# A change to a kernel

A Trainium2 kernel in Tile for eight cores. Each change is traced through the code before it is run; then its result is given, and at the end why.

## The inputs

From the reference program:

~~~python
D_MODEL = 1024
BATCH = 1
SEQ = 256
DEPTH = 2
CHUNK = 64
HEAD_DIM = 64
EPS = 1e-6
ATTN_HEADS = 8
ATTN_WIDTH = ATTN_HEADS * HEAD_DIM
LEFT_CHUNKS = 8
BAND_CHUNKS = LEFT_CHUNKS + 1
BAND_LEN = BAND_CHUNKS * CHUNK
MAX_REL = 128
REL_TABLE = MAX_REL + CHUNK
SSM_WIDTH = D_MODEL // 4
SSM_GROUP = 16
SSM_GROUPS = SSM_WIDTH // SSM_GROUP
SSM_STATE = 64
DT_MIN = 1e-3
DT_MAX = 1e-1
RET_HEADS = 4
RET_WIDTH = RET_HEADS * HEAD_DIM
ROPE_BASE = 10000.0
MIX_WIDTH = ATTN_WIDTH + SSM_WIDTH + RET_WIDTH
IN_WIDTH = 3 * ATTN_WIDTH + SSM_WIDTH + 4 * RET_WIDTH
N_GROUPS = 4
EXPERTS_PER_GROUP = 8
N_EXPERTS = N_GROUPS * EXPERTS_PER_GROUP
TOP_K = 2
EXPERT_FF = 256
kernel_name = "hybrid_streaming_encoder_hmoe"
~~~

The reference program's inputs, by name, type and shape, before any split over the cores:

~~~text
x: bfloat16 [1, 256, 1024]
c: bfloat16 [1, 1024]
norm1_g: bfloat16 [2, 1024]
norm2_g: bfloat16 [2, 1024]
w_ada: bfloat16 [2, 1024, 6144]
b_ada: bfloat16 [2, 6144]
w_in: bfloat16 [2, 1024, 2816]
attn_rel_bias: bfloat16 [2, 8, 192]
ssm_a_re: bfloat16 [2, 16, 64]
ssm_a_im: bfloat16 [2, 16, 64]
ssm_log_dt: bfloat16 [2, 16]
ssm_b_re: bfloat16 [2, 16, 64, 16]
ssm_b_im: bfloat16 [2, 16, 64, 16]
ssm_c_re: bfloat16 [2, 16, 16, 64]
ssm_c_im: bfloat16 [2, 16, 16, 64]
ssm_d: bfloat16 [2, 256]
ssm_w_glu: bfloat16 [2, 256, 256]
ssm_b_glu: bfloat16 [2, 256]
ret_gn_g: bfloat16 [2, 256]
w_out: bfloat16 [2, 1024, 1024]
moe_w_group: bfloat16 [2, 1024, 4]
moe_b_group: bfloat16 [2, 4]
moe_w_expert: bfloat16 [2, 1024, 32]
moe_b_expert: bfloat16 [2, 32]
moe_w_gate: bfloat16 [2, 32, 1024, 256]
moe_w_up: bfloat16 [2, 32, 1024, 256]
moe_w_down: bfloat16 [2, 32, 256, 1024]
final_g: bfloat16 [1024]
~~~

## The kernel

This version passes the check below. Parts that the changes do not touch are left out, as marked.

~~~python
import math
import numpy as np
import ml_dtypes
import concourse.bass as bass
from concourse import mybir
BF = mybir.dt.bfloat16
F32 = mybir.dt.float32
I32 = mybir.dt.int32
E = mybir.EngineType
A = mybir.ActivationFunctionType
O = mybir.AluOpType
X = mybir.AxisListType.X
# ... lines 13 to 15 left out
MAGIC = 12582912.0
C1 = 6.28125
C2 = 2.0 * math.pi - C1
# ... lines 19 to 38 left out
def _tables():
    bf = ml_dtypes.bfloat16
    ident = np.eye(128, dtype=np.float32)
    anti = ident[::-1].copy()
    ones = np.full((128, 128), 1.0 / 1024.0, np.float32)
# ... lines 44 to 67 left out
    lg = np.log1p(-np.exp2(-5.0 - np.arange(4)))
    dec = np.zeros((4, 128, 384), np.float32)
    for h in range(4):
        for j in range(128):
            for n in range(384):
                i, jj = (n, j) if n < 256 else (n - 128, j + 128)
                if i >= jj:
                    dec[h, j, n] = math.exp(lg[h] * (i - jj)) / 8.0
    return cst, sel.reshape(4, 512).astype(bf), dec.astype(bf)
def kernel(tc, ins, outs):
# ... lines 78 to 85 left out
    V, S, G, PE, SP = nc.vector, nc.scalar, nc.gpsimd, nc.tensor, nc.sync
    sync = mybir.DependencyInfo(mybir.DependencyClass.Sync, mybir.DependencyReason.DATA)
    def tt(o, a, b, op, e=None):
        return (e or V).tensor_tensor(out=o, in0=a, in1=b, op=op)
    def ts(o, a, s1, op0, s2=None, op1=None, e=None):
        kw = {} if op1 is None else dict(op1=op1)
        return (e or V).tensor_scalar(out=o, in0=a, scalar1=s1, scalar2=s2, op0=op0, **kw)
    def stt(o, a, s, b, op0, op1):
        return V.scalar_tensor_tensor(out=o, in0=a, scalar=s, in1=b, op0=op0, op1=op1)
# ... lines 95 to 99 left out
    ):
        def ps(dt=F32, name="ps"):
            return pm.tile([128, 512 if dt == F32 else 1024], dt, name=name, tag="ps")
# ... lines 103 to 106 left out
        h2k = [[kp.tile([128, 2, 512], BF, name=f"h2k{l}{j}") for j in range(2)] for l in range(2)]
        msk = [kp.tile([128, 2, 4], BF, name=f"msk{l}") for l in range(2)]
        cwk = [kp.tile([128, 2, 4], BF, name=f"cwk{l}") for l in range(2)]
        mrv = [[kp.tile([128, 8, 64], BF, name=f"mrv{l}{j}") for j in range(4)] for l in range(2)]
        hT1 = [[kp.tile([128, 4, 256], BF, name=f"hT1_{l}{j}") for j in range(2)] for l in range(2)]
        fin = [kp.tile([128, 2, 256], BF, name=f"fin{j}") for j in range(4)]
        shared = [t[:] for t in modp + yta + yts + ytr + sum(h2k, []) + msk + cwk + sum(mrv, []) + hT1[0] + hT1[1] + fin]
        with tc.collective(replica_groups=RG, shared_outs=shared, sems=len(shared)) as cc:
            nsem = [0]
            def xchg(dst, src, **kw):
                sem = cc.sems[nsem[0]]
                nsem[0] += 1
                inc = cc.remote_dma_broadcast_einops(dst, src, remote_sem=sem, **kw)
                cc.wait_inc(sem, inc, acquire=[dst])
            paced = []
            WINDOW = 4
            def pload(o, i):
                d = SP.dma_start(out=o, in_=i)
                if len(paced) >= WINDOW:
                    tc.add_manual_dep(d.ins, paced[-WINDOW].ins.name, sync, reason="pace")
                paced.append(d)
                return d
            ccol = kp.tile([128, 1], BF, name="ccol")
            SP.dma_start(out=ccol[:], in_=ins["c"][:, :].rearrange("o p -> p o"))
            wada = kp.tile([128, 6144], BF, name="wada", tag="wada")
            SP.dma_start(out=wada[:, 0:2048], in_=ins["w_ada"][0, :, 0:2048])
            xown = kp.tile([32, 1024], BF, name="xown")
            cst = kp.tile([128, 2304], BF, name="cst")
            SP.dma_start(out=cst[:, 0:256], in_=cst_d[:, 0:256])
            SP.dma_start(out=xown[:], in_=ins["x"][0, bass.ds(pid * 32, 32), :])
            rb = kp.tile([2, 192], BF, name="rb")
            bgl = kp.tile([1, 2, 256], BF, name="bgl")
            are = kp.tile([128, 2], BF, name="are")
            aim = kp.tile([128, 2], BF, name="aim")
            ldt = kp.tile([128, 2], BF, name="ldt")
            for g in range(2):
                G.dma_start(out=ldt[g * 64:(g + 1) * 64, :],
                            in_=bass.AP(ins["ssm_log_dt"][:, :].tensor, g, [[0, 64], [2, 2]]))
            G.dma_start(out=are[:], in_=ins["ssm_a_re"][:, :, :].rearrange("l g p -> (g p) l"))
            G.dma_start(out=aim[:], in_=ins["ssm_a_im"][:, :, :].rearrange("l g p -> (g p) l"))
# ... lines 147 to 152 stand in the diff
            onesrow = kp.tile([1, 32], BF, name="onesrow")
            V.memset(onesrow[:], 1.0)
            bbs = [kp.tile([128, 2, 32], BF, name=f"bb{l}") for l in range(2)]
            for l in range(2):
                V.memset(bbs[l][:], 0.0)
            cb = kp.tile([32, 2, 2, 128], BF, name="cb")
            V.memset(cb[:], 0.0)
            ident, ones = cst[:, 0:128], cst[:, 128:256]
# ... lines 161 to 180 left out
            plain = lambda o, i: SP.dma_start(out=o, in_=i)
            load_win(0, plain, range(2))
            rowsA = kp.tile([96, 128], BF, name="rowsA")
            SP.dma_start(out=rowsA[:], in_=ins["b_ada"][:, :].rearrange("l (j p) -> (l j) p", p=128))
            rowsB = kp.tile([40, 128], BF, name="rowsB")
            SP.dma_start(out=rowsB[0:16, :], in_=ins["norm1_g"][:, :].rearrange("l (j p) -> (l j) p", p=128))
            SP.dma_start(out=rowsB[16:32, :], in_=ins["norm2_g"][:, :].rearrange("l (j p) -> (l j) p", p=128))
            SP.dma_start(out=rowsB[32:40, :], in_=ins["final_g"][:].rearrange("(j p) -> j p", p=128))
            SP.dma_start(out=rb[:], in_=ins["attn_rel_bias"][:, :, :].rearrange("l h n -> (l h) n"))
# ... lines 190 to 193 left out
            dec = kp.tile([128, 384], BF, name="dec")
            gng = kp.tile([128, 2, 32], BF, name="gng")
            gnh = kp.tile([128, 2, 32], F32, name="gnh")
            mod = kp.tile([128, 96], F32, name="mod")
            bada = kp.tile([128, 96], F32, name="bada")
            gvec = kp.tile([128, 40], F32, name="gvec")
            scal = kp.tile([128, 4, 8], F32, name="scal")
# ... lines 201 to 206 stand in the diff
                    PE.matmul(p[:, j:j + 1], lhsT=w[:, (c0 % 48 + j) * 128:(c0 % 48 + j + 1) * 128],
                              rhs=cond[:], start=True, stop=True)
                m = kp.tile([128, n], F32, name=f"mods{i}")
                def go():
                    last = V.tensor_copy(m[:], p[:, 0:n])
                    xchg(modp[i][:], m[:], repeat="R p f -> S p R f")
                    return last
# ... lines 214 to 229 stand in the diff
                    S.activation(out=sq[:, 4 * j:4 * j + 4], in_=xT[:, 4 * j:4 * j + 4], func=A.Square)
                    for k in range(4 * j, 4 * j + 4):
                        PE.matmul(p[:, 0:32], lhsT=ones, rhs=sq[:, k, :], start=(k == 0), stop=(k == 7))
                if pre is not None:
                    pre()
                if nwarm:
                    warm(nwarm)
                m = wk.tile([128, 32], F32, name="nms")
                S.activation(out=m[:], in_=p[:, 0:32], func=A.Sqrt, bias=epst[:])
                xs = wk.tile([128, 8, 32], F32, name="nxs")
                r = wk.tile([128, 32], F32, name="nrs")
                rb_ = r[:].unsqueeze(1).to_broadcast([128, 4, 32])
                if r_first:
                    V.reciprocal(out=r[:], in_=m[:])
                    for j in range(2):
                        q = slice(4 * j, 4 * j + 4)
                        mark["x"] = tt(xs[:, q], xT[:, q], rb_, O.mult)
                    V.tensor_copy(rbx[:, 0:127], rb[:, 0:1].to_broadcast([2, 127]))
                    V.tensor_copy(rbx[:, 127:319], rb[:])
                    V.tensor_copy(rbx[:, 319:512], rb[:, 191:192].to_broadcast([2, 193]))
                    SP.dma_start(out=scr[:, :], in_=rbx[:])
                s, sh = scale_shift()
                sb = [s[:, 4 * j:4 * j + 4].unsqueeze(2).to_broadcast([128, 4, 32]) for j in range(2)]
                if not r_first:
                    for j in range(2):
                        q = slice(4 * j, 4 * j + 4)
                        tt(xs[:, q], xT[:, q], sb[j], O.mult)
                    mark["r"] = V.reciprocal(out=r[:], in_=m[:])
                if reload is not None:
                    S.activation(out=dmy[0:1, 1:2], in_=m[0:1, 0:1], func=reload, scale=0.0)
                qs = [slice(4 * j, 4 * j + 4) for j in range(2)]
                xr = [wk.tile([128, 4, 32], F32, name=f"nxr{j}") for j in range(2)]
# ... lines 262 to 277 stand in the diff
                    if l == 0:
                        mod_recv(0, 0, 16)
                    else:
                        mod_recv(2, 48, 16)
                    return make_scale(l, 0)
                h1b = [kp.tile([128, 4, 32], BF, name=f"h1b{l}{j}") for j in range(2)]
                last = norm(xT, ss, [t[:] for t in h1b], nwarm=(20 if l == 0 else 16), r_first=(l == 0), reload=reload, pre=pre)
                for j in range(2):
                    xchg(hT1[l][j][:], h1b[j][:], repeat="R p k t -> S p k (R t)")
                return last
            cosT, ssA, ssB = [], [], []
            def ssm_tables(l, extra=()):
                c2 = kp.tile([128, 512], BF, name=f"cosT{l}")
                s2 = kp.tile([128, 512], BF, name=f"sinA{l}")
                s3 = kp.tile([128, 512], BF, name=f"sinB{l}")
                jobs = [(o, s_, None) for o, s_ in extra] + [(c2[:, 0:256], 0.25, l), (s2[:, 0:256], 0.0, l)]
                fs, ks = [], []
                for i, (o, s_, l_) in enumerate(jobs):
                    n = 2 if l_ is None else 256
                    f = wk.tile([128, n], F32, name=f"scf{n}{i % 2}", tag=f"scf{n}{i % 2}")
                    if l_ is None:
                        ts(f[:], fr[:], s_, O.add)
                    else:
                        ts(f[:], trow, fr[:, l:l + 1], O.mult, s_, O.add)
                    fs.append(f)
                for i, (o, s_, l_) in enumerate(jobs):
                    n = 2 if l_ is None else 256
                    k_ = wk.tile([128, n], F32, name=f"sck{n}{i % 2}", tag=f"sck{n}{i % 2}")
                    ts(k_[:], fs[i][:], MAGIC, O.add, MAGIC, O.subtract)
                    ks.append(k_)
                for f, k_ in zip(fs, ks):
                    tt(f[:], f[:], k_[:], O.subtract)
                for f, (o, s_, l_) in zip(fs, jobs):
                    S.activation(out=o, in_=f[:], func=A.Sin, scale=TWO_PI)
                cosT.append(c2)
                ssA.append(s2)
                ssB.append(s3)
                def fin():
                    G.tensor_copy(c2[:, 256:512], c2[:, 0:256])
                    ts(s2[:, 256:512], s2[:, 0:256], -1.0, O.mult, e=G)
                    G.tensor_copy(s3[:, 0:256], s2[:, 0:256])
                    G.tensor_copy(s3[:, 256:512], s2[:, 0:256])
                return fin
            def ssm_weights(l):
# ... lines 322 to 324 left out
                ts(t1[:], br[:, l], wr[:, l:l + 1], O.mult)
                ts(t2[:], br[:, l], wi[:, l:l + 1], O.mult)
                for g in range(2):
                    q = slice(g * 64, (g + 1) * 64)
                    tt(bb[q, 0, g * 16:(g + 1) * 16], t1[q, 0, :], t2[q, 1, :], O.subtract)
                    tt(bb[q, 1, g * 16:(g + 1) * 16], t1[q, 1, :], t2[q, 0, :], O.add)
            def ssm_weights_t(l):
# ... lines 332 to 334 left out
                for j in range(2):
                    PE.transpose(p[0:32, j * 128:(j + 1) * 128], bb[:, j, :], ident)
# ... lines 337 to 339 left out
                for j in range(2):
                    PE.transpose(p[:, j * 32:(j + 1) * 32], cb[:, l, j, :], ident[0:32, 0:32])
                V.tensor_copy(cT[:, 0, :], p[:, 0:32])
                ts(cT[:, 1, :], p[:, 0:32], -1.0, O.mult)
                ts(cT[:, 2, :], p[:, 32:64], -1.0, O.mult)
                dg = kp.tile([32, 32], BF, name=f"dg{l}")
                ts(dg[:], ident[0:32, 0:32], dd[:, l:l + 1], O.mult)
                return bT, cT, dg
            def attn_bias(l):
# ... lines 349 to 351 left out
                b = kp.tile([128, 512], BF, name=f"bias{l}")
                tt(b[:], p[:], mask, O.add)
                return b
            S.activation(out=dmy[0:1, 0:1], in_=dmy[0:1, 1:2], func=A.Tanh)
            th = kp.tile([128, 1], F32, name="cth")
            S.activation(out=th[:], in_=ccol[:], func=A.Tanh, scale=0.5)
            cf = kp.tile([128, 1], F32, name="cf")
            ts(cf[:], ccol[:], 0.5, O.mult)
            stt(cond[:], th[:], 1.0, cf[:], O.add, O.mult)
            lamr, lami, dt = small("lamr"), small("lami"), small("dt")
# ... lines 362 to 372 stand in the diff
                    d = SP.dma_start(out=o, in_=i)
                    tc.add_manual_dep(d.ins, x.ins.name, sync, reason="behind the exchange")
                return ld
            load_win(0, behind(last), range(2, 5))
            SP.dma_start(out=cst[:, 256:512], in_=cst_d[:, 256:512])
            for j, nm in enumerate(("re", "im")):
                SP.dma_start(out=br[:, :, j, :], in_=ins["ssm_b_" + nm][:, :, :, :].rearrange("l g p c -> (g p) l c"))
            for j, nm in enumerate(("re", "im")):
                for g in range(2):
                    SP.dma_start(out=cb[g * 16:(g + 1) * 16, :, j, g * 64:(g + 1) * 64],
                                in_=ins["ssm_c_" + nm][:, g].rearrange("l c p -> c l p"))
            xT = kp.tile([128, 8, 32], F32, name="xT0")
            p = ps(BF)
            for k in range(8):
                PE.transpose(p[:, k * 32:(k + 1) * 32], xown[:, k * 128:(k + 1) * 128], ident[0:32, 0:32])
            V.tensor_copy(xT[:], p[:, 0:256].rearrange("p (k t) -> p k t", k=8))
            def rows_in():
# ... lines 390 to 408 stand in the diff
            SP.dma_start(out=hk[:], in_=bass.AP(scr[0:2, 0:384].tensor, 0, [[1, 128], [512, 2], [1, 384]]))
            SP.dma_start(out=dd[:], in_=ins["ssm_d"][:, :].rearrange("l p -> p l"))
            SP.dma_start(out=gng[:], in_=bass.AP(ins["ret_gn_g"][:, :].tensor, 0, [[0, 128], [32, 2], [1, 32]]))
            SP.dma_start(out=cst[:, 1152:1792], in_=cst_d[:, 1152:1792])
            SP.dma_start(out=dec[:], in_=dec_d[bass.ds(pid // 2, 1), :, :].rearrange("a p f -> p (a f)"))
            SP.dma_start(out=bgl[:], in_=ins["ssm_b_glu"][:, :].unsqueeze(0))
            SP.dma_start(out=cst[:, 1792:2304], in_=cst_d[:, 1792:2304])
            sn, cs = small("sn"), small("cs")
            ssm_tables(0, [(sn[:], 0.0), (cs[:], 0.25)])()
            S.activation(out=dmy[0:1, 3:4], in_=cs[0:1, 0:1], func=A.Exp, scale=0.0)
            G.tensor_scalar(out=gnh[:], in0=gng[:], scalar1=0.5, scalar2=None, op0=O.mult)
            tt(nr[:], rr[:], cs[:], O.mult)
            tt(ni[:], rr[:], sn[:], O.mult)
            ts(nr[:], nr[:], -1.0, O.add)
            t1_, t2_, t3_ = small("t1_"), small("t2_"), small("t3_")
            tt(t1_[:], ni[:], lami[:], O.mult)
            tt(wr[:], nr[:], lamr[:], O.mult)
            tt(t2_[:], ni[:], lamr[:], O.mult)
            tt(t3_[:], nr[:], lami[:], O.mult)
            tt(wr[:], wr[:], t1_[:], O.add)
            tt(wi[:], t2_[:], t3_[:], O.subtract)
            tt(wr[:], wr[:], den[:], O.mult)
            tt(wi[:], wi[:], den[:], O.mult)
            ssmw, bias = [], []
            wrt = kp.tile([128, 2, 8, 36], BF, name="wrt")
            rbb = kp.tile([1, 2, 36], BF, name="rbb")
            def load_router(l):
                pload(wrt[:, l, :, 0:4], ins["moe_w_group"][l].rearrange("(k p) f -> p k f", p=128))
                pload(wrt[:, l, :, 4:36], ins["moe_w_expert"][l].rearrange("(k p) f -> p k f", p=128))
            def load_wada(l, c0, n, after=None):
                for c in range(c0, c0 + n, 1024):
                    d = pload(wada[:, c:c + 1024], ins["w_ada"][l, :, c:c + 1024])
                    if after is not None:
# ... lines 442 to 453 left out
            def load_moe(l, after=None):
                ws = []
                for e in range(4):
# ... lines 457 to 460 left out
                    for k in (0, 4):
                        d = pload(gu[:, k:k + 4, 0, :], g_[:, k:k + 4, :])
                        if after is not None:
# ... lines 464 to 467 left out
                    ws.append((gu, d_))
# ... lines 469 to 472 left out
            SP.dma_start(out=rbb[:, :, 0:4], in_=ins["moe_b_group"][:, :].unsqueeze(0))
            SP.dma_start(out=rbb[:, :, 4:36], in_=ins["moe_b_expert"][:, :].unsqueeze(0))
            moew = load_moe(0)
            def mixers(l, hT, w, send):
# ... lines 477 to 492 left out
                if l == 0:
                    ssmw.append(ssm_weights_t(0))
                proj(pu, 32, 416, 4)
                if l == 0:
                    bias.append(attn_bias(0))
                bT, cT, dg = ssmw[l]
                u_ = wk.tile([32, 256], BF, name="u_")
                S.copy(out=u_[:], in_=pu[0:32, 0:256])
# ... lines 501 to 512 left out
                S.activation(out=q_[:], in_=pqk[0:64, 0:256], func=A.Copy, scale=0.125)
                b_ = wk.tile([128, 512], BF, name="b_", tag="b_")
                S.copy(out=b_[:], in_=pb[:])
                qr = wk.tile([64, 256], BF, name="qr")
                kr = wk.tile([64, 256], BF, name="kr")
                V.tensor_copy(k_[:], pqk[64:128, 0:256])
                tt(qr[:], r0[0:64, :], r1[0:64, :], O.add)
                tt(kr[:], r0[64:128, :], r1[64:128, :], O.add)
                ptm = ps(name="ptm")
                ptm3 = ptm[:].rearrange("p (i f) -> p i f", i=2)
                def token_major(i):
                    for k in range(8):
# ... lines 525 to 538 stand in the diff
                x0 = wk.tile([128, 512], BF, name="x0", tag="x0")
                x1 = wk.tile([128, 512], BF, name="x1", tag="x1")
                pz = ps(name="pzz")
                tt(z1[:, 256:512], b_[:, 0:256], ssA[l][:, 256:512], O.mult, e=G)
                tt(z0[:], b_[:], cosT[l][:], O.mult)
                tt(z1[:, 0:256], b_[:, 256:512], ssA[l][:, 0:256], O.mult)
                PE.matmul(pz[:, 0:256], lhsT=ident, rhs=z0[:, 0:256], start=True, stop=False)
                PE.matmul(pz[:, 256:512], lhsT=ident, rhs=z0[:, 256:512], start=False, stop=False)
                PE.matmul(pz[:, 0:256], lhsT=ident, rhs=z1[:, 0:256], start=False, stop=False)
                PE.matmul(pz[:, 256:512], lhsT=ident, rhs=z1[:, 256:512], start=False, stop=True)
                token_major(1)
                def scan(j):
                    c = slice(j * 256, (j + 1) * 256)
# ... lines 552 to 569 stand in the diff
                gg = wk.tile([128, 2, 32], F32, name="gg")
                tt(gg[:], vv[:, :, 128:160], gnh[:, l:l + 1, :].to_broadcast([128, 2, 32]), O.mult, e=G)
                tt(gt[:], gt[:], gg[:], O.mult, e=G)
                tt(gt[:], gt[:], gg[:], O.add, e=G)
                pyr = ps(name="pyr")
                PE.matmul(pyr[:, 0:64], lhsT=inn[:, 0:128], rhs=vv[:, 0, 64:128], start=True, stop=True)
                PE.matmul(pyr[:, 64:128], lhsT=inn[:, 128:256], rhs=vv[:, 0, 64:128], start=True, stop=False)
                PE.matmul(pyr[:, 64:128], lhsT=inn[:, 256:384], rhs=vv[:, 1, 64:128], start=False, stop=True)
                mv = wk.tile([128, 2, 2], F32, name="mv")
# ... lines 579 to 598 stand in the diff
                for j in range(1, 3):
                    PE.matmul(ppt[:, j * 128:(j + 1) * 128], lhsT=P_[:, j * 128:(j + 1) * 128], rhs=dgs[:, 1, :],
                              start=True, stop=True)
                py = ps(name="py")
                PE.matmul(py[0:32, 0:256], lhsT=dg[:], rhs=u_[:], start=True, stop=False)
                PE.matmul(py[0:32, 0:256], lhsT=cT[:, 2, :], rhs=x1[:, 0:256], start=False, stop=False)
                PE.matmul(py[0:32, 0:256], lhsT=cT[:, 0, :], rhs=x0[:, 0:256], start=False, stop=False)
                PE.matmul(py[0:32, 0:256], lhsT=cT[:, 2, :], rhs=x0[:, 256:512], start=False, stop=False)
                PE.matmul(py[0:32, 0:256], lhsT=cT[:, 1, :], rhs=x1[:, 256:512], start=False, stop=True)
                PT = wk.tile([128, 384], BF, name="PT")
                S.copy(out=PT[:], in_=ppt[:, 0:384])
                yr = wk.tile([128, 2, 32], F32, name="yr")
                for i in range(2):
                    stt(yr[:, i, :], pyr[:, i * 64:i * 64 + 32], mv[:, i, 0:1], gt[:, i, :], O.subtract, O.mult)
                yg = wk.tile([128, 2, 32], BF, name="yg")
                tt(yg[:], yr[:], rs[:].unsqueeze(2).to_broadcast([128, 2, 32]), O.mult)
# ... lines 615 to 618 left out
                for i in range(2):
                    PE.transpose(pyt[0:32, i * 128:(i + 1) * 128], yg[:, i, :], ident)
                ysT = wk.tile([32, 256], BF, name="ysT")
                S.activation(out=ysT[:], in_=py[0:32, 0:256], func=A.Gelu_apprx_tanh)
                send(1, ysT)
                ya = wk.tile([64, 256], BF, name="ya")
                S.copy(out=ya[:], in_=pya[0:64, 0:256])
# ... lines 626 to 630 left out
            for l in range(2):
                def send(j, src):
                    dst, h = ((yta, 4), (yts, 2), (ytr, 2))[j]
                    xchg(dst[l][:], src[:], rearrange="R (p h) (S t) -> S (R p) h t", sizes=dict(p=16, t=32, h=h))
# ... lines 635 to 639 left out
                def oproj(h, r_, last=False):
                    for m in range(8):
                        PE.matmul(po[:, m * 32:(m + 1) * 32], lhsT=wo[:, h, m * 128:(m + 1) * 128], rhs=r_,
                                  start=first[0], stop=(last and m == 7))
                        first[0] = False
                pg = ps(name="pg")
                for m in range(2):
                    PE.matmul(pg[:, m * 32:(m + 1) * 32], lhsT=bgl[:, l, m::2], rhs=onesrow[:], start=(m == 0), stop=False)
                ysh = wk.tile([128, 2, 32], F32, name="ysh")
                ts(ysh[:], ys[:], 0.5, O.mult)
# ... lines 650 to 656 left out
                S.activation(out=sg[:], in_=pg[:, 0:64], func=A.Tanh, scale=0.5)
                ys2 = wk.tile([128, 2, 32], BF, name="ys2")
                stt(ys2[:], sg[:].rearrange("p (a b) -> p a b", a=2), 1.0, ysh[:], O.add, O.mult)
                S.activation(out=dmy[0:1, 0:1], in_=sg[0:1, 0:1], func=A.Sqrt, scale=0.0)
                for h in range(2):
# ... lines 662 to 669 stand in the diff
                    g1 = mod[:, l * 48 + 16 + 4 * j: l * 48 + 20 + 4 * j].unsqueeze(2).to_broadcast([128, 4, 32])
# ... lines 671 to 718 stand in the diff
                PE.matmul(pp[:, 4:8], lhsT=full, rhs=msk[l][:, 0, :], start=False, stop=False)
                PE.matmul(pp[:, 8:12], lhsT=full, rhs=msk[l][:, 0, :], start=False, stop=False)
                PE.matmul(pp[:, 8:12], lhsT=full, rhs=msk[l][:, 1, :], start=False, stop=True)
                warm(6)
                sl = wk.tile([128, 8], F32, name="sl")
                tt(sl[:], pp[:, 0:8], mk8, O.mult)
                oh = wk.tile([128, 2, 4, CAP], BF, name="oh")
                for h in range(2):
                    tt(oh[:, h], slot.rearrange("p (e c) -> p e c", e=4),
                       sl[:, h * 4:h * 4 + 4].unsqueeze(2).to_broadcast([128, 4, CAP]), O.is_equal)
                ov = wk.tile([128, 1], F32, name="ov")
# ... lines 730 to 743 stand in the diff
                        for k in range(2 * j, 2 * j + 2):
                            PE.matmul(pgt[j][:, (k % 2) * 256:(k % 2 + 1) * 256],
                                      lhsT=h2k[l][k // 4][:, h, (k % 4) * 128:(k % 4 + 1) * 128],
                                      rhs=oh[:, h].rearrange("p e c -> p (e c)"),
                                      start=(h == 0 and k % 2 == 0), stop=(h == 1 and k % 2 == 1))
                hc = [wk.tile([128, 2, 256], BF, name=f"hc{j}", tag=("b_", "z0", "z1", "z")[j]) for j in range(4)]
                for j in range(4):
# ... lines 751 to 753 left out
                    else:
                        S.copy(out=o, in_=i_)
# ... lines 756 to 762 left out
                def scatter_matrix():
                    for h in range(2):
                        tt(woh[:, h], oh[:, h], cwk[l][:, h, :].unsqueeze(2).to_broadcast([128, 4, CAP]), O.mult, e=G)
# ... lines 766 to 768 left out
                    for a in range(2):
                        for h in range(2):
                            PE.transpose(pot[:, (a * 2 + h) * 128:(a * 2 + h + 1) * 128],
                                         woh[:, h, 2 * a:2 * a + 2, :].rearrange("p e c -> p (e c)"), ident)
                    for a in range(2):
                        S.copy(out=ohT[:, a, :].rearrange("p (s h q) -> p h s q", s=8, h=2),
                               in_=pot[:, a * 256:(a + 1) * 256].rearrange("p (h s q) -> p h s q", h=2, s=8))
                def gate_up(e):
# ... lines 777 to 786 left out
                    S.activation(out=a0[:], in_=pgu[:, 0:128], func=A.Silu)
# ... lines 788 to 797 left out
                def y_evac(py2, a):
                    y_ = [wk.tile([128, 512], BF, name=f"yy{a}{n}", tag=("x0", "x1", "scf2560", "sck2560")[a * 2 + n]) for n in range(2)]
                    V.tensor_copy(y_[0][:], py2[0][:])
                    S.copy(out=y_[1][:], in_=py2[1][:])
# ... lines 802 to 808 left out
                def overflow(es, acc):
                    ovw = wk.tile([128, 2, 4], F32, name="ovw")
                    ts(ovw[:].rearrange("p h e -> p (h e)"), sl[:], float(CAP) + 0.5, O.is_gt)
                    tt(ovw[:], ovw[:], cwk[l][:], O.mult)
                    if es[0] == 0:
                        for a in range(2):
                            pz = ps(BF, name="pz")
                            for k in range(4):
                                for h in range(2):
                                    PE.transpose(pz[:, (k * 2 + h) * 128:(k * 2 + h + 1) * 128],
                                                 h2k[l][a][:, h, k * 128:(k + 1) * 128], ident)
# ... lines 820 to 846 left out
                if l == 0:
                    ssmw.append(ssm_weights_t(1))
                    bias.append(attn_bias(1))
# ... lines 850 to 865 left out
                for j in range(4):
                    msrc = wk.tile([128, 2, 8, 32], BF, name=f"msrc{j}", tag=f"msrc{j % 2}", bufs=2)
                    for k in range(2):
                        m = 2 * j + k
                        src = acc[j][:, k * 256:(k + 1) * 256].rearrange("p (s t) -> p s t", s=8)
                        if j % 2 == 0:
                            ts(msrc[:, k], src, mod[:, g2o + m:g2o + m + 1], O.mult)
                        else:
                            last = S.activation(out=msrc[:, k], in_=src, func=A.Copy, scale=mod[:, g2o + m:g2o + m + 1])
                    xchg(mrv[l][j][:].rearrange("p r (k t) -> p r k t", k=2), msrc[:], rearrange="R p k S t -> S p R k t")
                if l == 0:
                    go()
                    def pl2(o, i):
                        d = pload(o, i)
                        tc.add_manual_dep(d.ins, last.ins.name, sync, reason="behind the exchange")
                    load_win(1, pl2, range(5, 9))
                    load_wada(1, 2048, 2048)
                S.activation(out=dmy[0:1, 2:3], in_=msrc[0:1, 1, 0, 0:1], func=A.Sqrt, scale=0.0)
                for j in range(2):
                    pz = ps(name="pz")
                    for i in range(2):
                        for r in range(8):
                            PE.matmul(pz[:, i * 64:(i + 1) * 64], lhsT=ident, rhs=mrv[l][2 * j + i][:, r, :],
                                      start=(i == 0 and r == 0), stop=(i == 1 and r == 7))
                    tt(xT2[:, 4 * j:4 * j + 4, :], pz[:, 0:128].rearrange("p (k t) -> p k t", k=4), xT1[:, 4 * j:4 * j + 4, :], O.add)
                xT = xT2
                if l == 0:
                    send_h1(1, xT)
# ... lines 894 to 897 left out
            sq = wk.tile([128, 8, 32], BF, name="nsq")
            yb = kp.tile([128, 8, 32], BF, name="yb")
            pn = ps(name="pn")
            pys = [ps(BF, name=f"pys{j}") for j in range(2)]
            for j in range(2):
                q = slice(4 * j, 4 * j + 4)
                S.activation(out=sq[:, q], in_=xT[:, q], func=A.Square)
                tt(yb[:, q], xT[:, q], gvec[:, 32 + 4 * j:36 + 4 * j].unsqueeze(2).to_broadcast([128, 4, 32]), O.mult)
                for k in range(4 * j, 4 * j + 4):
                    PE.matmul(pn[0:32, 0:1], lhsT=sq[:, k, :], rhs=ones[:, 0:1], start=(k == 0), stop=(k == 7))
                for k in range(4):
                    PE.transpose(pys[j][0:32, k * 128:(k + 1) * 128], yb[:, 4 * j + k, :], ident)
            rf = wk.tile([32, 2], F32, name="rf")
            S.activation(out=rf[:, 0:1], in_=pn[0:32, 0:1], func=A.Sqrt, bias=epst[0:32, :])
            V.reciprocal(out=rf[:, 1:2], in_=rf[:, 0:1])
            yo = [kp.tile([32, 256], BF, name=f"yo{j}") for j in range(4)]
            for j in (0, 2, 1, 3):
                src = pys[j // 2][0:32, (j % 2) * 256:(j % 2 + 1) * 256]
                if j < 2:
                    ts(yo[j][:], src, rf[:, 1:2], O.mult)
                else:
# ... lines 919 to 922 stand in the diff
~~~

## The check

Each version is built for the chip and then run in the instruction-level simulator with its race detector on. The run must end, and the outputs must be finite and agree with the reference within bounds. A version can fail by a data race, a semaphore race, a deadlock, NaN or inf, wrong values, a read of memory that it has not written, or a refusal by the build. The simulator fills memory that was never written with NaN and refuses most reads of bytes that still belong to an earlier tile. Tile gives a tile its slot at its first write; tiles of one tag take their slots in the order in which the code first writes them, while other ready work may be reordered; a deadlock over slots is found when the kernel is built. The race detector takes semaphore waits and drains, with what follows from them, as order. Queue order serves between TensorE's matmuls and transposes, except in the row-tile case below; on another engine it does not order a compute instruction's write after an earlier compute instruction's read, whatever the distance. It also counts as data races, when nothing orders them, two engines on one PSUM bank and 32-partition quadrant, reads included; two matmuls from different row tiles of one tiling mode into one bank and quadrant; and two Pool instructions in which different Q7 cores both read or both write the same 16 partitions, the cores being counted from each operand's start partition. A wait on an engine's compute instruction covers its earlier compute instructions. Most reads of SBUF or PSUM bytes last written under another tensor's name are refused, padding included.

## Change 1, to the kernel above

~~~diff
--- before.py
+++ after.py
@@ -147,6 +147,8 @@
             dmy = kp.tile([128, 4], F32, name="dmy")
             epst = kp.tile([128, 1], F32, name="epst")
             V.memset(dmy[:], 0.0)
+            econ = kp.tile([128, 2], F32, name="econ")
+            G.memset(econ[:], math.e)
             V.memset(epst[:], EPS)
             nhalf = kp.tile([128, 2], F32, name="nhalf")
             V.memset(nhalf[:], -0.5)
@@ -201,6 +203,10 @@
             cond = kp.tile([128, 1], BF, name="cond")
             small = lambda nm: kp.tile([128, 2], F32, name=nm)
             mark = {}
+            fills = []
+            def fill():
+                if fills:
+                    next(fills[0], None)
             def mod_send(i, w, c0, n):
                 p = ps(name="pmod")
                 for j in range(n):
@@ -214,16 +220,19 @@
                 return go
             def mod_recv(i, c0, n):
                 V.tensor_reduce(out=mod[:, c0:c0 + n], in_=modp[i][:].rearrange("p r j -> p j r"), axis=X, op=O.add)
+                fill()
                 tt(mod[:, c0:c0 + n], mod[:, c0:c0 + n], bada[:, c0:c0 + n], O.add)
+                fill()
             def make_scale(l, which):
                 sc = mod[:, l * 48 + which * 24 + 8: l * 48 + which * 24 + 16]
                 stt(scal[:, l * 2 + which, :], sc, 1.0, gvec[:, which * 16 + l * 8: which * 16 + l * 8 + 8], O.add, O.mult)
+                fill()
                 return scal[:, l * 2 + which, :], mod[:, l * 48 + which * 24: l * 48 + which * 24 + 8]
             def warm(n):
                 pw = ps(name="pw")
                 for i in range(n):
                     PE.matmul(pw[:, 0:256], lhsT=ident, rhs=cst[:, 0:256], start=(i == 0), stop=(i == n - 1))
-            def norm(xT, scale_shift, outs_bf, out_f=None, nwarm=0, r_first=False, reload=A.Exp, pre=None):
+            def norm(xT, scale_shift, outs_bf, nwarm=0, r_first=False, reload=A.Exp, pre=None):
                 sq = wk.tile([128, 8, 32], BF, name="nsq")
                 p = ps(name="pn")
                 for j in range(2):
@@ -262,16 +271,13 @@
                 shb = [sh[:, q].unsqueeze(2).to_broadcast([128, 4, 32]) for q in qs]
                 for j in range(2):
                     tt(xr[j][:], xs[:, qs[j]], sb[j] if r_first else rb_, O.mult)
-                if out_f is None:
-                    for j in range(2):
-                        last = tt(outs_bf[j], xr[j][:], shb[j], O.add)
-                    return last
+                    fill()
                 for j in range(2):
                     last = tt(outs_bf[j], xr[j][:], shb[j], O.add)
-                for j in range(2):
-                    tt(xr[j][:], xr[j][:], shb[j], O.add, e=(G if j else V))
-                for j in range(2):
-                    tt(out_f[:, qs[j]], xr[j][:], outs_bf[j], O.subtract, e=(G if j else V))
+                    fill()
+                if fills:
+                    for _ in fills.pop():
+                        pass
                 return last
             def send_h1(l, xT, reload=A.Exp, pre=None):
                 def ss():
@@ -362,11 +368,8 @@
             nr, ni, den, wr, wi, t0 = (small(n) for n in ("nr", "ni", "den", "wr", "wi", "t0"))
             ar, ai, rr, kk, fr = (small(n) for n in ("ar", "ai", "rr", "kk", "fr"))
             go = mod_send(0, wada, 0, 16)
-            S.activation(out=dt[:], in_=ldt[:], func=A.Exp)
-            V.tensor_copy(lamr[:], are[:])
-            tt(ar[:], lamr[:], dt[:], O.mult)
-            S.activation(out=rr[:], in_=ar[:], func=A.Exp)
             S.activation(out=dmy[0:1, 0:1], in_=epst[0:1, 0:1], func=A.Sqrt, scale=0.0)
+            G.tensor_tensor(out=dt[:], in0=econ[:], in1=ldt[:], op=O.pow)
             last = go()
             def behind(x):
                 def ld(o, i):
@@ -390,19 +393,30 @@
                 pT = ps(BF)
                 PE.transpose(pT[:, 0:96], rowsA[:], ident[0:96, 0:96])
                 PE.transpose(pT[:, 96:136], rowsB[:], ident[0:40, 0:40])
+                V.tensor_copy(lamr[:], are[:])
+                tt(ar[:], lamr[:], dt[:], O.mult)
+                G.tensor_tensor(out=rr[:], in0=econ[:], in1=ar[:], op=O.pow)
                 V.tensor_copy(bada[:], pT[:, 0:96])
                 V.tensor_copy(gvec[:], pT[:, 96:136])
+            def fill_ops():
                 V.tensor_copy(lami[:], aim[:])
                 tt(den[:], lamr[:], lamr[:], O.mult)
+                yield
                 tt(ai[:], lami[:], dt[:], O.mult)
+                yield
+                ts(kk[:], ai[:], 1.0 / (2 * math.pi), O.mult)
+                yield
+                ts(kk[:], kk[:], MAGIC, O.add, MAGIC, O.subtract)
                 tt(t0[:], lami[:], lami[:], O.mult)
-                ts(kk[:], ai[:], 1.0 / (2 * math.pi), O.mult)
+                yield
+                stt(fr[:], kk[:], -C1, ai[:], O.mult, O.add)
+                yield
+                stt(fr[:], kk[:], -C2, fr[:], O.mult, O.add)
                 tt(den[:], den[:], t0[:], O.add)
-                ts(kk[:], kk[:], MAGIC, O.add, MAGIC, O.subtract)
+                yield
+                ts(fr[:], fr[:], 1.0 / (2 * math.pi), O.mult)
                 V.reciprocal(out=den[:], in_=den[:])
-                stt(fr[:], kk[:], -C1, ai[:], O.mult, O.add)
-                stt(fr[:], kk[:], -C2, fr[:], O.mult, O.add)
-                ts(fr[:], fr[:], 1.0 / (2 * math.pi), O.mult)
+            fills.append(fill_ops())
             last = send_h1(0, xT, reload=A.Sin, pre=rows_in)
             load_win(0, behind(mark["x"]), range(5, 9))
             SP.dma_start(out=cst[:, 512:1152], in_=cst_d[:, 512:1152])
@@ -525,14 +539,16 @@
                         PE.matmul(ptm[:, i * 256:i * 256 + 160], lhsT=rhs(k)[:, i * 128:(i + 1) * 128],
                                   rhs=w[:, k, 256:416], start=(k == 0), stop=(k == 7))
                 token_major(0)
-                pin = ps(name="pin")
-                PE.matmul(pin[:, 0:256], lhsT=kr[:, 0:128], rhs=qr[:], start=True, stop=True)
-                PE.matmul(pin[:, 256:384], lhsT=kr[:, 128:256], rhs=qr[:, 128:256], start=True, stop=True)
                 pssc = ps(name="psc")
                 PE.matmul(pssc[:, 0:128], lhsT=ident, rhs=bias[l][:, 0:128], start=True, stop=False)
                 PE.matmul(pssc[:, 0:128], lhsT=q_[:, 0:128], rhs=k_[:, 0:128], start=False, stop=True)
                 PE.matmul(pssc[:, 256:512], lhsT=ident, rhs=bias[l][:, 256:512], start=True, stop=False)
                 PE.matmul(pssc[:, 256:512], lhsT=q_[:, 128:256], rhs=k_[:], start=False, stop=True)
+                pin = ps(name="pin")
+                PE.matmul(pin[:, 0:256], lhsT=kr[:, 0:128], rhs=qr[:], start=True, stop=True)
+                PE.matmul(pin[:, 256:384], lhsT=kr[:, 128:256], rhs=qr[:, 128:256], start=True, stop=True)
+                innf = wk.tile([128, 384], BF, name="innf")
+                S.copy(out=innf[:], in_=pin[:, 0:384])
                 z0 = wk.tile([128, 512], BF, name="z0", tag="z0")
                 z1 = wk.tile([128, 512], BF, name="z1", tag="z1")
                 z = wk.tile([128, 512], BF, name="z", tag="z")
@@ -552,18 +568,18 @@
                     V.tensor_tensor_scan(out=z[:, c], data0=rr[:, l:l + 1].to_broadcast([128, 256]),
                                          data1=pz[:, c], initial=0.0, op0=O.mult, op1=O.add)
                 inn = wk.tile([128, 384], BF, name="inn")
-                tt(inn[:], pin[:, 0:384], dec[:], O.mult)
+                tt(inn[:], innf[:], dec[:], O.mult, e=G)
                 mx = wk.tile([128, 2], F32, name="mx")
                 V.reduce_max(out=mx[:, 0:1], in_=pssc[:, 0:128], axis=X, negate=True)
                 V.reduce_max(out=mx[:, 1:2], in_=pssc[:, 256:512], axis=X, negate=True)
+                P_ = wk.tile([128, 384], BF, name="P_")
+                sm = wk.tile([128, 2], F32, name="sm")
+                S.activation(out=P_[:, 0:128], in_=pssc[:, 0:128], func=A.Exp, bias=mx[:, 0:1], accum_out=sm[:, 0:1])
+                S.activation(out=P_[:, 128:384], in_=pssc[:, 256:512], func=A.Exp, bias=mx[:, 1:2], accum_out=sm[:, 1:2])
                 vv = wk.tile([128, 2, 160], BF, name="vv")
                 S.copy(out=vv[:], in_=ptm3[:, :, 0:160])
                 gt = wk.tile([128, 2, 32], F32, name="gt")
                 S.activation(out=gt[:], in_=ptm3[:, :, 128:160], func=A.Tanh, scale=0.5)
-                P_ = wk.tile([128, 384], BF, name="P_")
-                sm = wk.tile([128, 2], F32, name="sm")
-                S.activation(out=P_[:, 0:128], in_=pssc[:, 0:128], func=A.Exp, bias=mx[:, 0:1], accum_out=sm[:, 0:1])
-                S.activation(out=P_[:, 128:384], in_=pssc[:, 256:512], func=A.Exp, bias=mx[:, 1:2], accum_out=sm[:, 1:2])
                 S.activation(out=dmy[0:1, 0:1], in_=epst[0:1, 0:1], func=A.Gelu_apprx_tanh, scale=0.0)
                 scan(0)
                 tt(x1[:, 0:256], z[:, 0:256], ssB[l][:, 0:256], O.mult, e=G)
@@ -579,20 +595,20 @@
                 st6 = [wk.tile([128, 6], F32, name=f"st6{i}") for i in range(2)]
                 vr = wk.tile([128, 2], F32, name="vr")
                 rs = wk.tile([128, 2], F32, name="rs")
-                for i in range(2):
-                    V.bn_stats(out=st6[i][:], in_=pyr[:, i * 64:(i + 1) * 64])
+                scan(1)
                 dgs = wk.tile([128, 2, 128], BF, name="dgs")
                 V.reciprocal(out=sm[:], in_=sm[:])
                 for i in range(2):
-                    V.bn_aggr(out=mv[:, i, :], in_=st6[i][:])
+                    V.bn_stats(out=st6[i][:], in_=pyr[:, i * 64:(i + 1) * 64])
                 for i in range(2):
                     ts(dgs[:, i, :], ident, sm[:, i:i + 1], O.mult)
+                for i in range(2):
+                    V.bn_aggr(out=mv[:, i, :], in_=st6[i][:])
+                tt(x0[:], z[:], cosT[l][:], O.mult)
                 ts(vr[:], mv[:, :, 1], EPS, O.add)
                 G.tensor_tensor(out=rs[:], in0=vr[:], in1=nhalf[:], op=O.pow)
-                scan(1)
                 warm(4)
                 msend = mod_send(1 + 2 * l, wada, 16 + 48 * l, 32)
-                tt(x0[:], z[:], cosT[l][:], O.mult)
                 tt(x1[:, 256:512], z[:, 256:512], ssB[l][:, 256:512], O.mult)
                 ppt = ps(name="ppt")
                 PE.matmul(ppt[:, 0:128], lhsT=P_[:, 0:128], rhs=dgs[:, 0, :], start=True, stop=True)
@@ -662,8 +678,20 @@
                     oproj(6 + h, yr[:, h, :])
                 for h in range(2):
                     oproj(4 + h, ys2[:, h, :], last=(h == 1))
-                warm(5)
                 mod_recv(1 + 2 * l, 16 + 48 * l, 32)
+                s_, sh_ = make_scale(l, 1)
+                shh = wk.tile([128, 8], BF, name="shh")
+                shl = wk.tile([128, 8], BF, name="shl")
+                V.tensor_copy(shh[:], sh_)
+                tt(shl[:], sh_, shh[:], O.subtract)
+                pc = ps(name="pc")
+                PE.matmul(pc[0:32, 0:36], lhsT=onesrow[:], rhs=rbb[:, l, :], start=True, stop=False)
+                for hl in (shh, shl):
+                    for k in range(8):
+                        PE.matmul(pc[0:32, 0:36], lhsT=hl[:, k:k + 1].to_broadcast([128, 32]), rhs=wrt[:, l, k, :],
+                                  start=False, stop=(hl is shl and k == 7))
+                pcs = wk.tile([32, 36], F32, name="pcs")
+                S.copy(out=pcs[:], in_=pc[0:32, 0:36])
                 xT1 = kp.tile([128, 8, 32], F32, name=f"x1T{l}")
                 qs = [slice(4 * j, 4 * j + 4) for j in range(2)]
                 for j in range(2):
@@ -671,48 +699,87 @@
                     tt(xT1[:, qs[j]], po[:, 128 * j:128 * j + 128].rearrange("p (k t) -> p k t", k=4), g1, O.mult)
                 for j in range(2):
                     tt(xT1[:, qs[j]], xT1[:, qs[j]], xT[:, qs[j]], O.add)
-                h2l = kp.tile([128, 8, 32], BF, name=f"h2l{l}")
+                sq = wk.tile([128, 8, 32], BF, name="nsq")
+                pn = ps(name="pn")
+                pt = ps(name="pt")
+                for j in range(2):
+                    S.activation(out=sq[:, qs[j]], in_=xT1[:, qs[j]], func=A.Square)
+                    for k in range(4 * j, 4 * j + 4):
+                        PE.matmul(pn[:, 0:32], lhsT=ones, rhs=sq[:, k, :], start=(k == 0), stop=(k == 7))
+                        PE.matmul(pt[0:32, 0:1], lhsT=sq[:, k, :], rhs=ones[:, 0:1], start=(k == 0), stop=(k == 7))
+                xs = wk.tile([128, 8, 32], F32, name="nxs")
+                xh = wk.tile([128, 8, 32], BF, name="xh")
+                xl = wk.tile([128, 8, 32], BF, name="xl")
+                for j in range(2):
+                    tt(xs[:, qs[j]], xT1[:, qs[j]], s_[:, qs[j]].unsqueeze(2).to_broadcast([128, 4, 32]), O.mult)
+                for j in range(2):
+                    V.tensor_copy(xh[:, qs[j]], xs[:, qs[j]])
+                for j in range(2):
+                    tt(xl[:, qs[j]], xs[:, qs[j]], xh[:, qs[j]], O.subtract, e=(G if j else V))
+                m = wk.tile([128, 33], F32, name="nmr")
+                S.activation(out=m[:, 0:32], in_=pn[:, 0:32], func=A.Sqrt, bias=epst[:])
+                S.activation(out=m[0:32, 32:33], in_=pt[0:32, 0:1], func=A.Sqrt, bias=epst[0:32, :])
+                r = wk.tile([128, 33], F32, name="nrr")
+                V.reciprocal(out=r[:, 0:32], in_=m[:, 0:32])
+                V.reciprocal(out=r[0:32, 32:33], in_=m[0:32, 32:33])
+                S.activation(out=dmy[0:1, 1:2], in_=m[0:1, 0:1], func=A.Exp, scale=0.0)
+                pr = ps(name="pr")
+                for k in range(8):
+                    PE.matmul(pr[0:32, 0:36], lhsT=xh[:, k, :], rhs=wrt[:, l, k, :], start=(k == 0), stop=False)
+                for k in range(8):
+                    PE.matmul(pr[0:32, 0:36], lhsT=xl[:, k, :], rhs=wrt[:, l, k, :], start=False, stop=(k == 7))
                 h2b = kp.tile([128, 8, 32], BF, name=f"h2b{l}")
-                norm(xT1, lambda: make_scale(l, 1), [h2b[:, 0:4], h2b[:, 4:8]], h2l, nwarm=8)
+                xr = [wk.tile([128, 4, 32], F32, name=f"nxr{j}") for j in range(2)]
+                rb_ = r[:, 0:32].unsqueeze(1).to_broadcast([128, 4, 32])
+                shb = [sh_[:, q].unsqueeze(2).to_broadcast([128, 4, 32]) for q in qs]
+                tt(xr[0][:], xs[:, qs[0]], rb_, O.mult)
+                lg = wk.tile([32, 36], F32, name="lg")
+                stt(lg[:], pr[0:32, 0:36], r[0:32, 32:33], pcs[:], O.mult, O.add)
+                tt(xr[1][:], xs[:, qs[1]], rb_, O.mult)
+                gm = wk.tile([32, 8], F32, name="gm")
+                V.reduce_max(out=gm[:, 0:1], in_=lg[:, 0:4], axis=X)
+                tt(h2b[:, qs[0]], xr[0][:], shb[0], O.add)
+                mk = wk.tile([32, 4], F32, name="mk")
+                ts(mk[:], lg[:, 0:4], gm[:, 0:1], O.is_ge, -1.0, O.add)
+                tt(h2b[:, qs[1]], xr[1][:], shb[1], O.add)
+                em = wk.tile([32, 4, 8], F32, name="em")
+                stt(em[:], mk[:].unsqueeze(2).to_broadcast([32, 4, 8]), 1e30,
+                    lg[:, 4:36].rearrange("p (g e) -> p g e", g=4), O.mult, O.add)
+                em2 = em[:].rearrange("p g e -> p (g e)")
+                ts(gm[:, 1:2], gm[:, 0:1], -1.0, O.mult)
+                m8 = wk.tile([32, 8], F32, name="m8")
+                V.max(out=m8[:], in_=em2)
+                pk = ps(BF, name="pk")
+                for k in range(8):
+                    PE.transpose(pk[0:32, k * 128:(k + 1) * 128], h2b[:, k, :], ident)
+                h2t = [wk.tile([32, 512], BF, name=f"h2t{j}") for j in range(2)]
+                mks = kp.tile([32, 32], BF, name=f"mks{l}")
+                ts(mks[:], em2, m8[:, 1:2], O.is_ge)
+                xchg(msk[l][:], mks[:], rearrange="R (h p) (S e) -> S (R p) h e", sizes=dict(p=16, e=4))
+                ts(gm[:, 4:5], m8[:, 0:1], -1.0, O.mult)
+                warm(14)
+                ge = wk.tile([32, 4], F32, name="ge")
+                ee = wk.tile([32, 32], F32, name="ee")
+                S.copy(out=h2t[0][:], in_=pk[0:32, 0:512])
+                xchg(h2k[l][0][:], h2t[0][:], repeat="R (h p) f -> S (R p) h f", sizes=dict(p=16))
+                S.copy(out=h2t[1][:], in_=pk[0:32, 512:1024])
+                xchg(h2k[l][1][:], h2t[1][:], repeat="R (h p) f -> S (R p) h f", sizes=dict(p=16))
+                S.activation(out=ge[:], in_=lg[:, 0:4], func=A.Exp, bias=gm[:, 1:2], accum_out=gm[:, 2:3])
+                S.activation(out=ee[:], in_=em2, func=A.Exp, bias=gm[:, 4:5])
+                S.activation(out=dmy[0:1, 2:3], in_=ee[0:1, 0:1], func=A.Silu, scale=0.0)
+                cw = wk.tile([32, 32], F32, name="cw")
+                stt(cw[:], em2, m8[:, 1:2], ee[:], O.is_ge, O.mult)
+                V.reduce_sum(out=gm[:, 3:4], in_=cw[:], axis=X)
+                tt(gm[:, 3:4], gm[:, 3:4], gm[:, 2:3], O.mult)
+                V.reciprocal(out=gm[:, 3:4], in_=gm[:, 3:4])
+                cwb = kp.tile([32, 32], BF, name=f"cwb{l}")
+                ts(cwb[:], cw[:], gm[:, 3:4], O.mult)
+                xchg(cwk[l][:], cwb[:], rearrange="R (h p) (S e) -> S (R p) h e", sizes=dict(p=16, e=4))
                 if l == 0:
                     wada = kp.tile([128, 6144], BF, name="wada", tag="wada")
                     win.append(kp.tile([128, 8, 448], BF, name="win", tag="win"))
                     load_wada(1, 0, 2048)
                     load_win(1, pload, range(5))
-                pr = ps(name="pr")
-                for k in range(8):
-                    PE.matmul(pr[0:32, 0:36], lhsT=h2b[:, k, :], rhs=wrt[:, l, k, :], start=(k == 0), stop=False)
-                pk = ps(BF, name="pk")
-                for k in range(8):
-                    PE.transpose(pk[0:32, k * 128:(k + 1) * 128], h2b[:, k, :], ident)
-                h2t = [wk.tile([32, 512], BF, name=f"h2t{j}") for j in range(2)]
-                PE.matmul(pr[0:32, 0:36], lhsT=onesrow[:], rhs=rbb[:, l, :], start=False, stop=False)
-                for k in range(8):
-                    PE.matmul(pr[0:32, 0:36], lhsT=h2l[:, k, :], rhs=wrt[:, l, k, :], start=False, stop=(k == 7))
-                gm = wk.tile([32, 8], F32, name="gm")
-                V.reduce_max(out=gm[:, 0:1], in_=pr[0:32, 0:4], axis=X)
-                mk = wk.tile([32, 4], F32, name="mk")
-                ts(mk[:], pr[0:32, 0:4], gm[:, 0:1], O.is_ge, -1.0, O.add)
-                em = wk.tile([32, 4, 8], F32, name="em")
-                stt(em[:], mk[:].unsqueeze(2).to_broadcast([32, 4, 8]), 1e30,
-                    pr[0:32, 4:36].rearrange("p (g e) -> p g e", g=4), O.mult, O.add)
-                em2 = em[:].rearrange("p g e -> p (g e)")
-                m8 = wk.tile([32, 8], F32, name="m8")
-                V.max(out=m8[:], in_=em2)
-                mks = kp.tile([32, 32], BF, name=f"mks{l}")
-                ts(mks[:], em2, m8[:, 1:2], O.is_ge)
-                xchg(msk[l][:], mks[:], rearrange="R (h p) (S e) -> S (R p) h e", sizes=dict(p=16, e=4))
-                warm(14)
-                for j in range(2):
-                    S.copy(out=h2t[j][:], in_=pk[0:32, j * 512:(j + 1) * 512])
-                    xchg(h2k[l][j][:], h2t[j][:], repeat="R (h p) f -> S (R p) h f", sizes=dict(p=16))
-                ts(gm[:, 1:2], gm[:, 0:1], -1.0, O.mult)
-                ts(gm[:, 4:5], m8[:, 0:1], -1.0, O.mult)
-                ge = wk.tile([32, 4], F32, name="ge")
-                S.activation(out=ge[:], in_=pr[0:32, 0:4], func=A.Exp, bias=gm[:, 1:2], accum_out=gm[:, 2:3])
-                ee = wk.tile([32, 32], F32, name="ee")
-                S.activation(out=ee[:], in_=em2, func=A.Exp, bias=gm[:, 4:5])
-                S.activation(out=dmy[0:1, 2:3], in_=ee[0:1, 0:1], func=A.Silu, scale=0.0)
                 mk8 = msk[l][:].rearrange("p h e -> p (h e)")
                 pp = ps(name="pp")
                 PE.matmul(pp[:, 0:8], lhsT=tri, rhs=mk8, start=True, stop=False)
@@ -730,14 +797,6 @@
                 V.reduce_max(out=ov[:], in_=pp[:, 8:12], axis=X)
                 ovi = wk.tile([128, 1], I32, name="ovi")
                 ts(ovi[:], ov[:], float(CAP) + 0.5, O.is_gt)
-                cw = wk.tile([32, 32], F32, name="cw")
-                stt(cw[:], em2, m8[:, 1:2], ee[:], O.is_ge, O.mult)
-                V.reduce_sum(out=gm[:, 3:4], in_=cw[:], axis=X)
-                tt(gm[:, 3:4], gm[:, 3:4], gm[:, 2:3], O.mult)
-                V.reciprocal(out=gm[:, 3:4], in_=gm[:, 3:4])
-                cwb = kp.tile([32, 32], BF, name=f"cwb{l}")
-                ts(cwb[:], cw[:], gm[:, 3:4], O.mult)
-                xchg(cwk[l][:], cwb[:], rearrange="R (h p) (S e) -> S (R p) h e", sizes=dict(p=16, e=4))
                 pgt = [ps(name=f"pgt{j}") for j in range(4)]
                 for j in range(4):
                     for h in range(2):
@@ -919,4 +978,4 @@
                     S.activation(out=yo[j][:], in_=src, func=A.Copy, scale=rf[:, 1:2])
             for j in (0, 2, 1, 3):
                 xchg(fin[j][:], yo[j][:], repeat="R (p h) f -> S (R p) h f", sizes=dict(p=16))
-                SP.dma_start(out=out[0].rearrange("(q h) f -> q h f", h=2)[:, :, 256 * j:256 * j + 256], in_=fin[j][:])
+                (SP if j < 2 else S).dma_start(out=out[0].rearrange("(q h) f -> q h f", h=2)[:, :, 256 * j:256 * j + 256], in_=fin[j][:])
~~~

### Trace

1. Hunks in order.
 - `econ` [128,2] F32 in `kp`, set to e by GpSimd.
 - `fills`/`fill()`, called in `mod_recv`, `make_scale` and `norm`; `norm` loses `out_f`.
 - `dt` moves from ScalarE Exp to GpSimd `O.pow`; `lamr`, `ar`, `rr` move into `rows_in`.
 - The remaining SSM scalars become the generator `fill_ops`.
 - Mixers: `pssc` goes ahead of `pin` under PSUM tag "ps"; new `wk` tile `innf`; `inn` is computed on GpSimd; `P_` goes ahead of `vv`; `scan(1)` and `x0` move earlier.
 - MoE: the router is rebuilt from `shh/shl`, `pc`, `pcs`, `pn`, `pt`, `xh/xl`, `pr`, `lg`; `h2l` goes; the `cwk` exchange and the `wada`/`win` reloads move.
 - Last: two output DMAs are issued from ScalarE.

2. Generator, run by hand. `norm` at l=0 calls `pre()` (`rows_in`), then `scale_shift()`. The fills are 2 in `mod_recv`, 1 in `make_scale`, 2 in the `xr` loop and 2 in the output loop: seven.
 - The segments are: `lami`,`den`; `ai`; `kk`; `kk` MAGIC,`t0`; `fr`; `fr`,`den`+`t0`; `fr`, reciprocal. Also seven.
 - The seventh `next` runs off the end and returns the default None; `fills.pop()` then iterates nothing. Later `fill()` calls see an empty list.

3. Does any segment read something unwritten? Segment 1 reads `lamr`, written in `rows_in` by `V.tensor_copy(lamr[:], are[:])`. Segment 2 reads `dt`, from the pow before `go()`. `t0` (segment 4) precedes its use in segment 6, and the reciprocal is last. `fr` is read by `ssm_tables(0, ...)`, called after `send_h1` returns. `rr` is read by `tt(nr[:], rr[:], cs[:], O.mult)`, later still. `bada` is still copied in `rows_in`, before `mod_recv` adds it. Every read has its writer earlier under the same name.

4. Is the pow legal and exact enough? `rs` already uses GpSimd pow with F32 tensors. Here `ldt` is BF beside F32 `econ`; a GpSimd multiply of BF `vv` with F32 `gnh` shows mixed inputs already accepted on that engine. All operands are in SBUF, which GpSimd may reach. e in fp32 is off by about 3e-8 relative: negligible. All operands start at partition 0, so each Q7 core keeps its own 16 partitions.

5. Retention path. `pin` columns 0:256 and 256:384 are two single matmuls; the second `start` clears bits only, and the first region is complete. `S.copy(out=innf[:], in_=pin[:, 0:384])` reads exactly the 384 written columns. GpSimd then reads only `innf` and `dec`, both in SBUF. That respects the Trainium skill's PSUM page: GpSimd cannot touch PSUM. The extra bf16 rounding is of the size of the one `inn` takes anyway.

6. Could swapping `pssc` and `pin` close a slot cycle? `pssc` needs `bias`, `q_`, `k_`; `pin` needs `kr`, `qr`; neither needs the other. `pin` now frees after a ScalarE copy that waits on nothing later. `pz` frees earlier, since `scan(1)` precedes the `bn_stats`. `ptm` frees after `vv` and `gt`, which now sit behind the two Exp; those need `mx`, and `mx` needs `pssc`, already written. `pyr`, which needs `vv`, comes after in the code. No cycle appears; the pool's count is in lines left out.

7. PSUM sharing of `pssc`: the first Exp needs only `mx[:, 0:1]`, so could it run beside the second `reduce_max` in that bank? Same-bank accesses by two engines within a tensor are serialised by the scheduler, and the pair was there before. `x0` reads all of `z` after `scan(1)`, by code order and a tracked dependency. `mv` is aggregated after `bn_stats`, and `vr` after that.

8. Router algebra. The logits should be ((x·s·r)+sh)·W+b. `pc` holds sh·W+b, with sh split into `shh`+`shl`. `pr` holds (xh+xl)·W. `r[0:32, 32:33]` comes from `pt`, whose output partition is the token, because `sq[:, k, :]` is stationary. `lg` is `pr*r+pcs`. Identity holds, and the hi/lo split keeps about 16 bits as `h2b+h2l` did.
 - Indices at l=1: `mod_recv(3, 64, 32)` fills 64..95; `make_scale(1,1)` reads 80:88 and 72:80. Both are inside.

9. Operand rules there.
 - `stt(lg...)` has one PSUM tensor (`pr`) and SBUF `pcs`; `pcs` exists because two PSUM inputs would fail.
 - `hl[:, k:k+1].to_broadcast([128, 32])` as stationary operand has column step 0. The tensor-engine page of the Trainium skill gives fast weight load a step range of -1,023 to 1,024, which includes 0, and that mode needs 128 columns in any case. No printed line rejects it.
 - `pc`'s opening K=1 matmul followed by K=128 ones into one bank starts at row 0, in another tiling mode, so it is not the counted case of two row tiles of one mode.

10. Unwritten bytes: `m` and `r` are [128,33], with column 32 written only on partitions 0:32. Reads are `m[:, 0:32]`, `m[0:32, 32:33]`, `r[:, 0:32]` and `r[0:32, 32:33]`, all matching. `pt[0:32, 0:1]` is wholly written by eight matmuls. `gm` columns: 0 then 1, 4, 2, 3; each is written before use, 2 by `accum_out` of `ge` ahead of the multiply.

11. PSUM groups `pn` and `pt` interleave, but each tile has its own bank, so one `start` cannot clear the other's bits. New live tiles by `pk`: `po` until `xT1`, `pc` until `pcs`, `pn`, `pt`, `pr`, `pk`. That is six at most, all with readers that depend on nothing later.

12. Exchanges: `sem = cc.sems[nsem[0]]` counts calls. The order was `msk`, `h2k` 0, `h2k` 1, `cwk` and still is; the number is unchanged. `cwb` needs only local `em2`, `m8`, `ee`, `gm`, so sending it earlier waits on no received data. `ee` and `ge` are emitted before `cw`.

13. Reloads: the new `wada` and `win` tiles are made after the old ones' last reads in `mixers`, and `load_wada` writes the rebound name. No other pload stands in the jumped lines, so the pacing list keeps its order.

14. Final DMAs: ScalarE may issue HWDGE DMAs. The four writes take disjoint 256-column bands. `yo[2]` and `yo[3]` are emitted on ScalarE before either DMA, so waiting there for `fin[2]` withholds nothing a peer needs in code order.

15. Space: new `wk` bytes are about 768+16+16+144+512+512+132+132+144, some 2.4 KiB per buffer; two `h2l` tiles (1 KiB) leave. The buffer count and total are in lines left out, so no sum can be formed.

16. Weighing: no fault was found on the printed lines. The riskiest new access is the GpSimd product fed from `pin`, closed by the `S.copy` into `innf`; next come the zero-step stationary operand and the unseen space total. The forecast is a pass.

Verdict before the run: it passes the check (chance of passing: 82 in 100).

### Result

The version passed the check.

## Why change 1 passed

A near version read memory that it had not written, or went out of bounds:

~~~text
concourse.bass_interp.WorkerFailure: Worker process crashed during simulation: 1 (exit code 1), 4 (exit code 1), 6 (exit code 1), 7 (exit code 1), 8 (exit code 1)
Worker 1 raised RuntimeError: Attempt to read data for psum tensor pn_807 (id: 28) accessed memory that's potentially conflicting with
- pyr_596 (line 102, id: 18)
(The other workers' errors are in this exception's `raised`, and on stderr.)
~~~

From that version to this one:

~~~diff
--- before.py
+++ after.py
@@ -702,9 +702,10 @@
                 sq = wk.tile([128, 8, 32], BF, name="nsq")
                 pn = ps(name="pn")
+                pt = ps(name="pt")
                 for j in range(2):
                     S.activation(out=sq[:, qs[j]], in_=xT1[:, qs[j]], func=A.Square)
                     for k in range(4 * j, 4 * j + 4):
-                        PE.matmul(pn[:, 0:32], lhsT=ones, rhs=sq[:, k, :], start=(k == 0), stop=False)
-                        PE.matmul(pn[0:32, 32:33], lhsT=sq[:, k, :], rhs=ones[:, 0:1], start=False, stop=(k == 7))
+                        PE.matmul(pn[:, 0:32], lhsT=ones, rhs=sq[:, k, :], start=(k == 0), stop=(k == 7))
+                        PE.matmul(pt[0:32, 0:1], lhsT=sq[:, k, :], rhs=ones[:, 0:1], start=(k == 0), stop=(k == 7))
                 xs = wk.tile([128, 8, 32], F32, name="nxs")
                 xh = wk.tile([128, 8, 32], BF, name="xh")
@@ -717,7 +718,9 @@
                     tt(xl[:, qs[j]], xs[:, qs[j]], xh[:, qs[j]], O.subtract, e=(G if j else V))
                 m = wk.tile([128, 33], F32, name="nmr")
-                S.activation(out=m[:], in_=pn[:, 0:33], func=A.Sqrt, bias=epst[:])
+                S.activation(out=m[:, 0:32], in_=pn[:, 0:32], func=A.Sqrt, bias=epst[:])
+                S.activation(out=m[0:32, 32:33], in_=pt[0:32, 0:1], func=A.Sqrt, bias=epst[0:32, :])
                 r = wk.tile([128, 33], F32, name="nrr")
-                V.reciprocal(out=r[:], in_=m[:])
+                V.reciprocal(out=r[:, 0:32], in_=m[:, 0:32])
+                V.reciprocal(out=r[0:32, 32:33], in_=m[0:32, 32:33])
                 S.activation(out=dmy[0:1, 1:2], in_=m[0:1, 0:1], func=A.Exp, scale=0.0)
                 pr = ps(name="pr")
~~~

The easiest place to break was the per-token statistic of the rebuilt router. Its matmul writes `pt[0:32, 0:1]`, 32 partitions and one column, while the same statistic, with the tokens along the columns and repeated on every partition, fills `pn[:, 0:32]` on all 128.

In this version the two have separate PSUM tiles, and each reader names only written bytes: `in_=pn[:, 0:32]`, and `in_=pt[0:32, 0:1]` with `bias=epst[0:32, :]`. The two reciprocals are split in the same way, so column 32 of `m` and `r` is touched on partitions 0 to 31 only.

The near version put the token column into `pn[0:32, 32:33]` and read `in_=pn[:, 0:33]`. Column 32 of partitions 32 to 127 was never written under `pn`; those bytes still belonged to an earlier tile of tag "ps". The message says so: a read of `pn_807` conflicts with `pyr_596`. `pyr` was written on all partitions in columns 0 to 127, column 32 included.

The deciding rule is the check's: most reads of bytes last written under another tensor's name are refused, this one among them. Separate banks also let both groups open with `start=(k == 0)` without clearing each other's written-bits, which the PSUM page ties to a bank and quadrant.

On a chip. No chip run of this version is shown, and a pass in the simulator leaves that open.

The trace in hindsight. The forecast was right. Step 10 decided it: it matched the writes and reads of column 32 in `m` and `r` and found `pt[0:32, 0:1]` wholly written; step 11 adds the separate banks.

One figure is slightly off: the bytes listed in step 15 add up to 2,376, about 2.3 KiB and not 2.4, and nothing rests on it. Step 16's "riskiest new access is the GpSimd product fed from `pin`" is a matter of weighing, and it points away from the place where the near version broke, the token column beside `pn`.

The pass settles, for the checker, the zero-step stationary operand of step 9, the mixed-dtype pow of step 4 and the space left open in step 15. Steps 6 and 15 rested on left-out lines for the pool's count and total.

To carry over. When a narrower matmul result is put beside a full-height one, check that every reader's partition and column range covers only bytes written under that tile's name, since a reused PSUM slot still holds its earlier tile's.
